# A change to a kernel

A Trainium2 kernel in Tile. Each change is traced through the code before it is run; then its result is given, and at the end why.

## The inputs

From the reference program:

~~~python
D_MODEL = 1024
BATCH = 1
SEQ = 256
DEPTH = 1
CHUNK = 64
D_CONV = D_MODEL
CONV_WIDTH = 31
D_SGU = D_MODEL
SGU_BLOCK = 128
SGU_GROUPS = 8
SGU_GROUP_DIM = D_SGU // SGU_GROUPS
D_IN = 2 * D_CONV + 2 * D_SGU + 2 * D_MODEL
SPLITS = (D_CONV, 2 * D_CONV, 2 * D_CONV + 2 * D_SGU, 2 * D_CONV + 2 * D_SGU + D_MODEL)
N_EXPERTS = 32
TOP_K = 4
D_EXPERT = D_MODEL
SWIGLU_LIMIT = 7.0
SWIGLU_ALPHA = 1.702
MOE_BLOCK = 128
LN_EPS = 1e-5
DEEPNORM_ALPHA = float((2 * DEPTH) ** 0.25)
DEEPNORM_BETA = float((8 * DEPTH) ** -0.25)
kernel_name = "hybrid_conv_sgu_moe_deepnorm_adaln"
_drawn_inputs = setup_inputs
def setup_inputs(seed: int = 0) -> dict:
    key = jax.random.key(seed)
    ks = jax.random.split(key, 32)
    L, D = DEPTH, D_MODEL
    return {
        "x": _normal(ks[0], (BATCH, SEQ, D), 1.0),
        "c": _normal(ks[1], (BATCH, D), 1.0),
        "w_mod": _normal(ks[2], (L, D, 6 * D), 0.5 * D ** -0.5),
        "b_mod": _normal(ks[3], (L, 6 * D), 0.02),
        "w_in": _normal(ks[4], (L, D, D_IN), D ** -0.5),
        "b_in": _normal(ks[5], (L, D_IN), 0.02),
        "conv_w": _normal(ks[6], (L, CONV_WIDTH, D_CONV), CONV_WIDTH ** -0.5),
        "conv_b": _normal(ks[7], (L, D_CONV), 0.02),
        "ln_a_g": 1.0 + _normal(ks[8], (L, D_CONV), 0.05),
        "ln_a_b": _normal(ks[9], (L, D_CONV), 0.02),
        "w_a": _normal(ks[10], (L, D_CONV, D), D_CONV ** -0.5),
        "b_a": _normal(ks[11], (L, D), 0.02),
        "ln_v_g": 1.0 + _normal(ks[12], (L, D_SGU), 0.05),
        "ln_v_b": _normal(ks[13], (L, D_SGU), 0.02),
        "w_s": _normal(ks[14], (L, SGU_GROUPS, SGU_BLOCK, SGU_BLOCK), SGU_BLOCK ** -0.5),
        "b_s": 1.0 + _normal(ks[15], (L, SGU_GROUPS, SGU_BLOCK), 0.1),
        "w_b": _normal(ks[16], (L, D_SGU, D), D_SGU ** -0.5),
        "b_b": _normal(ks[17], (L, D), 0.02),
        "w_out": _normal(ks[18], (L, D, D), DEEPNORM_BETA * D ** -0.5),
        "b_out": _normal(ks[19], (L, D), 0.02),
        "post1_g": 1.0 + _normal(ks[20], (L, D), 0.05),
        "post1_b": _normal(ks[21], (L, D), 0.02),
        "w_router": _normal(ks[22], (L, D, N_EXPERTS), D ** -0.5),
        "b_router": _normal(ks[23], (L, N_EXPERTS), 0.01),
        "w_gu": _normal(ks[24], (L, N_EXPERTS, D, 2 * D_EXPERT), D ** -0.5),
        "b_gu": _normal(ks[25], (L, N_EXPERTS, 2 * D_EXPERT), 0.02),
        "w_dn": _normal(ks[26], (L, N_EXPERTS, D_EXPERT, D), DEEPNORM_BETA * D_EXPERT ** -0.5),
        "b_dn": _normal(ks[27], (L, N_EXPERTS, D), 0.02),
        "post2_g": 1.0 + _normal(ks[28], (L, D), 0.05),
        "post2_b": _normal(ks[29], (L, D), 0.02),
    }
def setup_inputs(seed=0):
    import zlib
    import numpy as np
    out = dict(_drawn_inputs(seed))
    spreads = {}
    factors = {'b_mod': 4.417,
     'b_in': 8.0,
     'conv_b': 8.0,
     'ln_a_g': 24.209,
     'ln_a_b': 49.231,
     'b_a': 36.194,
     'ln_v_g': 25.128,
     'ln_v_b': 53.924,
     'b_s': 7.572,
     'b_b': 39.865,
     'b_out': 8.0,
     'b_router': 31.959,
     'b_gu': 26.384,
     'b_dn': 8.0,
     'post2_b': 2.931}
    for name, (base, spread) in spreads.items():
        noise = np.random.default_rng([zlib.crc32(name.encode()), seed]).standard_normal(out[name].shape)
        drawn = base * np.exp(spread * noise) if base else spread * noise
        out[name] = __import__('jax').numpy.asarray(drawn.astype(out[name].dtype))
    for name, factor in factors.items():
        out[name] = (out[name] * factor).astype(out[name].dtype)
    return out
~~~

## The kernel

This version passes the check below. Parts that the changes do not touch are left out, as marked.

~~~python
from contextlib import ExitStack
import concourse.bass as bass
import concourse.tile as tile
from concourse import mybir
from concourse.bass import ds
from concourse.masks import make_identity
from concourse._compat import with_exitstack
F32 = mybir.dt.float32
F32R = mybir.dt.float32r
I32 = mybir.dt.int32
U32 = mybir.dt.uint32
AF = mybir.ActivationFunctionType
ALU = mybir.AluOpType
ET = mybir.EngineType
PSUM = bass.MemoryType.PSUM
P = 128
T = 256
NT = 2
D = 1024
KC = 8
E = 32
TOPK = 4
TAPS = 31
PADL = TAPS - 1
NJOB = 40
NSTATIC = 31
NMAX = 39
LN_EPS = 1e-5
ALPHA = float(2.0 ** 0.25)
SW_A = 1.702
OFF = 1000.0
C_CONVB, C_LNAG, C_LNAB, C_BA, C_BB, C_LNVG, C_LNVB, C_BIN = 31, 32, 33, 34, 35, 36, 37, 38
NPAR = 44
NAT_V = (0, 2, 3)
NAT_U = (0, 2, 3)
NAT_G = (0, 2, 3)
NAT_B = ()
NAT_A = ()
NAT_O = ()
NAT_E = ()
AHEAD = 2
NSPL = 2
N_RAW, N_HI, N_LO = 4, 9, 5
MANUAL = {ET.DVE}
@with_exitstack
def kernel_body(ctx, tc, a, out):
    nc = tc.nc
    pe, ve, sc, gp, sp = nc.tensor, nc.vector, nc.scalar, nc.gpsimd, nc.sync
    const = ctx.enter_context(tc.tile_pool(name="const", bufs=1))
    rawp = ctx.enter_context(tc.tile_pool(name="rawp", bufs=N_RAW))
    hip = ctx.enter_context(tc.tile_pool(name="hip", bufs=N_HI))
    lop = ctx.enter_context(tc.tile_pool(name="lop", bufs=N_LO))
    a8 = ctx.enter_context(tc.tile_pool(name="a8", bufs=8))
    yap = ctx.enter_context(tc.tile_pool(name="yap", bufs=1))
    sm = ctx.enter_context(tc.tile_pool(name="sm", bufs=2))
    big = ctx.enter_context(tc.tile_pool(name="big", bufs=3, space=PSUM))
    msp = ctx.enter_context(tc.tile_pool(name="msp", bufs=2, space=PSUM))
    mix = ctx.enter_context(ExitStack())
    rows = mix.enter_context(tc.tile_pool(name="rows", bufs=5))
    tmp = mix.enter_context(tc.tile_pool(name="tmpm", bufs=2))
    uid = [0]
    def nm(s):
        uid[0] += 1
        return f"{s}_{uid[0]}"
    def A8(shape, dt=F32, name="a8"):
        return a8.tile(shape, dt, name=nm(name), tag="a8")
    def BIG():
        return big.tile([P, D], F32, name=nm("big"), tag="big")
    def MS():
        return msp.tile([P, 512], F32, name=nm("ms"), tag="ms")
    def ROW(name, n=P):
        return rows.tile([n, D], F32, name=nm(name), tag="row")
    def f(t):
        return t.bitcast(F32)
    def split(src, hi, lo):
        sc.copy(hi, src)
        ve.tensor_tensor(lo, src, f(hi), op=ALU.subtract)
    def raw_tile():
        return rawp.tile([P, 2 * D], F32, name=nm("raw"), tag="raw")
    def bc_ap(ap, n):
        return bass.AP(tensor=ap.tensor, offset=ap.offset, ap=[[0, P], [1, n]])
    def bcast_pair(n0, n1, eng):
        t = A8([P, 2, D], name="pair")
        for i, n in enumerate((n0, n1)):
            eng.dma_start(t[:, i], bc_ap(a[n], D))
        return t
    class Chunk:
        def __init__(self, load, native):
            self.load, self.native = load, native
            self.raw = self.hi = self.lo = None
    chunks = []
    issued = [0]
    def chunk(i):
        while issued[0] <= min(i + AHEAD, len(chunks) - 1):
# ... lines 95 to 97 left out
            if not c.native:
                c.hi, c.lo = [], []
                for q in range(NSPL):
                    n = 2 * D // NSPL
                    hi = hip.tile([P, n], F32R, name=nm("hi"), tag="hi")
                    lo = lop.tile([P, n], F32R, name=nm("lo"), tag="lo")
                    split(c.raw[:, q * n:(q + 1) * n], hi, lo)
                    for o in range(0, n, D):
                        c.hi.append(hi[:, o:o + D])
                        c.lo.append(lo[:, o:o + D])
        return chunks[i]
    def load_rows2(w, c0, ci):
        raw = raw_tile()
        sp.dma_start(raw.rearrange("p (k c) -> p k c", k=2),
                     w[ci * 256:(ci + 1) * 256, c0:c0 + D].rearrange("(k p) c -> p k c", p=P))
        return raw
    seq = {}
    def push_block(key, w, c0, native):
        seq[key] = len(chunks)
        for ci in range(4):
            chunks.append(Chunk(lambda ci=ci: load_rows2(w, c0, ci), ci in native))
    for b, nat in ((1, ()), (0, ()), (3, NAT_V), (2, NAT_U), (5, NAT_G), (4, NAT_G)):
        push_block(("in", b), a["w_in"][0], b * D, nat)
    push_block("b", a["w_b"][0], 0, NAT_B)
    push_block("a", a["w_a"][0], 0, NAT_A)
    push_block("out", a["w_out"][0], 0, NAT_O)
    st = [dict() for _ in range(NMAX)]
    def expert_reg(j):
        if "e" not in st[j]:
            st[j]["e"] = sp.value_load(ints[0:1, j:j + 1], min_val=0, max_val=E - 1)
        return st[j]["e"]
    def load_gu(j, k):
        raw = raw_tile()
        if j == 0:
            src = a["w_gu"][0, 0, k * P:(k + 1) * P]
        else:
            src = a["w_gu"][0, ds(expert_reg(j), 1), k * P:(k + 1) * P].rearrange("o p c -> p (o c)")
        sp.dma_start(raw, src)
        return raw
    def load_dn(j, ci):
        raw = raw_tile()
        if j == 0:
            src = a["w_dn"][0, 0, ci * 256:(ci + 1) * 256].rearrange("(k p) c -> p k c", p=P)
        else:
            src = a["w_dn"][0, ds(expert_reg(j), 1), ci * 256:(ci + 1) * 256].rearrange("o (k p) c -> p (o k) c", p=P)
        sp.dma_start(raw.rearrange("p (k c) -> p k c", k=2), src)
        return raw
    def push_gu(j):
        seq["gu", j] = len(chunks)
        for k in range(KC):
            chunks.append(Chunk(lambda k=k: load_gu(j, k), k in NAT_E))
    def push_dn(j):
        seq["dn", j] = len(chunks)
        for ci in range(4):
            chunks.append(Chunk(lambda ci=ci: load_dn(j, ci), False))
    for j in range(NSTATIC):
        push_gu(j)
        if j:
            push_dn(j - 1)
    push_dn(NSTATIC - 1)
    crow = tmp.tile([KC, P], F32, name="crow", tag="m2")
    sp.dma_start(crow, a["c"][0].rearrange("(k p) -> k p", p=P))
    ident = const.tile([P, P], F32, name="ident")
    make_identity(nc, ident)
    ones = const.tile([P, P], F32, name="ones")
    gp.memset(ones, 1.0)
    csil = tmp.tile([KC, P], F32, name="csil", tag="m2")
    sc.activation(csil, crow, AF.Silu)
    condT = const.tile([P, KC], F32, name="condT")
    pc = MS()
    pe.transpose(pc[:, :KC], csil, ident[:KC, :KC])
    ve.tensor_copy(condT, pc[:, :KC])
    def mod_chunk(part, k):
        raw = raw_tile()
        sp.dma_start(raw, a["w_mod"][0, k * P:(k + 1) * P, part * 2048:(part + 1) * 2048])
        return raw
    def mod_acc(part):
        acc = A8([P, 2048], name="macc")
        gp.memset(acc, 0.0)
        gp.dma_start(acc[0:1], a["b_mod"][0:1, part * 2048:(part + 1) * 2048])
        return acc
    def mod_add(acc, raw, k):
        ve.scalar_tensor_tensor(acc, raw, condT[:, k:k + 1], acc, op0=ALU.mult, op1=ALU.add)
# ... lines 181 to 190 left out
    onesD = const.tile([P, P], F32, name="onesD")
    gp.memset(onesD, 1.0 / D)
    jp = tmp.tile([P, P], F32, name="jp", tag="m2")
    gp.iota(jp, pattern=[[1, P]], base=0, channel_multiplier=-1, allow_small_or_imprecise_dtypes=True)
    iota_s = const.tile([P, P], F32, name="iota_s")
    gp.iota(iota_s, pattern=[[1, P]], base=1, channel_multiplier=0, allow_small_or_imprecise_dtypes=True)
    pio = const.tile([P, 1], F32, name="pio")
    gp.iota(pio, pattern=[[0, 1]], base=0, channel_multiplier=1, allow_small_or_imprecise_dtypes=True)
    eps = const.tile([P, 1], F32, name="eps")
    gp.memset(eps, LN_EPS)
    rep = const.tile([E, P], F32, name="rep")
    gp.iota(rep.rearrange("p (q e) -> p q e", q=4), pattern=[[0, 4], [1, E]], base=0, channel_multiplier=-1,
            allow_small_or_imprecise_dtypes=True)
    gp.tensor_scalar(rep, rep, 0.0, None, op0=ALU.is_equal)
    hmask = const.tile([P, 2], F32, name="hmask")
# ... lines 206 to 208 left out
    triu = const.tile([P, P], F32, name="triu")
    gp.tensor_scalar(triu, jp, 0.0, None, op0=ALU.is_ge)
    strict = const.tile([E, E], F32, name="strict")
    gp.tensor_scalar(strict, jp[:E, :E], 0.0, None, op0=ALU.is_gt)
    dshift = const.tile([P, P], F32, name="dshift")
    gp.tensor_tensor(dshift, jp, jp, op=ALU.mult)
    gp.tensor_scalar(dshift, dshift, 4096.0, None, op0=ALU.is_equal)
    pio1 = const.tile([P, 1], F32, name="pio1")
    gp.tensor_scalar(pio1, pio, OFF + 1.0, None, op0=ALU.add)
    hi64 = const.tile([P, 1], F32, name="hi64")
    gp.tensor_scalar(hi64, pio, 64.0, -64.0, op0=ALU.is_ge, op1=ALU.mult)
    e0 = const.tile([E, 1], F32, name="e0")
    gp.tensor_scalar(e0, pio[:E], 0.0, None, op0=ALU.is_equal)
    iota_j = const.tile([E, NJOB], F32, name="iota_j")
    gp.tensor_scalar(iota_j, iota_s[:E, :NJOB], -1.0, None, op0=ALU.add)
    def ln_stats(src):
        bst = sm.tile([P, 2, 6], F32, name=nm("bst"), tag="bst")
        for i in range(2):
            ve.bn_stats(bst[:, i], src[:, i * 512:(i + 1) * 512])
        mv = sm.tile([P, 2], F32, name=nm("mv"), tag="mv")
        ve.bn_aggr(mv, bst)
        rs = sm.tile([P, 1], F32, name=nm("rs"), tag="rs")
        sc.activation(rs, mv[:, 1:2], AF.Sqrt, bias=eps, scale=1.0)
        ve.reciprocal(rs, rs)
        return mv[:, 0:1], rs
    def ln_plain(dst, src):
        mu, rs = ln_stats(src)
        ve.tensor_scalar(dst, src, mu, rs, op0=ALU.subtract, op1=ALU.mult)
    def ln_affine(dst, src, g, b):
        mu, rs = ln_stats(src)
        ve.scalar_tensor_tensor(dst, src, mu, g, op0=ALU.subtract, op1=ALU.mult)
        ve.scalar_tensor_tensor(dst, dst, rs, b, op0=ALU.mult, op1=ALU.add)
    ps0, ps1 = BIG(), BIG()
    outs = [t_[:, n * 512:(n + 1) * 512] for t_ in (ps0, ps1) for n in range(2)]
    for k in range(KC):
        if k:
            raws.append(mod_chunk(0, k))
        if k == 2:
            for t in range(NT):
                ln_plain(xs[:, t], xs[:, t])
        if k in (1, 3, 5):
            mod_add(acc, raws[k], k)
            continue
        if k == KC - 1:
            for n in range(4):
                pe.matmul(outs[n], lhsT=ones, rhs=acc[:, n * 512:(n + 1) * 512], start=False, stop=False)
        for n in (2, 3, 0, 1):
            pe.matmul(outs[n], lhsT=condT[:, k:k + 1].to_broadcast([P, P]), rhs=raws[k][:, n * 512:(n + 1) * 512],
                      start=k == 0, stop=k == KC - 1)
    for t in range(NT):
        ve.scalar_tensor_tensor(xs[:, t], ps1, 1.0, xs[:, t], op0=ALU.add, op1=ALU.mult)
        ve.tensor_tensor(xs[:, t], xs[:, t], ps0, op=ALU.add)
    hT = A8([P, KC, T], name="hT")
    hT_hi = A8([P, KC, T], F32R, "hThi")
    hT_lo = A8([P, KC, T], F32R, "hTlo")
    for kk in range(KC // 2):
        ps = MS()
        for i in range(2):
            k = kk * 2 + i
            for t in range(NT):
                pe.transpose(ps[:, i * T + t * P:i * T + (t + 1) * P], xs[:, t, k * P:(k + 1) * P], ident)
        k2s = slice(kk * 2, kk * 2 + 2)
        sc.copy(hT[:, k2s].rearrange("p k t -> p (k t)"), ps)
        split(hT[:, k2s], hT_hi[:, k2s], hT_lo[:, k2s])
    par = const.tile([P, KC, NPAR], F32, name="par")
    pt = MS()
    for k in range(KC):
        pe.transpose(pt[:, k * NPAR:(k + 1) * NPAR], prow[:, k * P:(k + 1) * P], ident[:NPAR, :NPAR])
    sc.copy(par, pt[:, :KC * NPAR].rearrange("p (k c) -> p k c", k=KC))
    def bcol(n, c):
        return par[:, n, c:c + 1]
    bgq = []
    def bg_step(budget):
        while bgq and budget > 0:
            cost, fn = bgq.pop(0)
            fn()
            budget -= cost
    def gemm_T(base, af, ahi, alo):
        accs = [BIG(), BIG()]
        for ci in range(4):
            ck = chunk(base + ci)
            for k2 in range(2):
                k = 2 * ci + k2
                for n in range(KC):
                    o = accs[n // 4][:, (n % 4) * T:(n % 4 + 1) * T]
                    s = slice(n * P, (n + 1) * P)
                    b0 = k == 0 and n % 2 == 0
                    b1 = k == KC - 1 and n % 2 == 1
                    if ck.native:
                        pe.matmul(o, lhsT=ck.raw[:, k2 * D + n * P:k2 * D + (n + 1) * P], rhs=af[:, k], start=b0, stop=b1)
                    else:
                        pe.matmul(o, lhsT=ck.hi[k2][:, s], rhs=ahi[:, k], start=b0, stop=False)
                        pe.matmul(o, lhsT=ck.hi[k2][:, s], rhs=alo[:, k], start=False, stop=False)
# ... lines 302 to 304 left out
    def z_block(b):
        return gemm_T(seq["in", b], hT, hT_hi, hT_lo)
    g1, sh2, sc2 = ROW("g1"), ROW("sh2"), ROW("sc2")
    g2c = const.tile([P, D], F32, name="g2c")
    modst = {}
    def mod1_add(k):
        if k == 0:
            modst["a1"] = mod_acc(1)
        mod_add(modst["a1"], mod_chunk(1, k), k)
    def mod1_fin():
        for h, r in enumerate((g1, sh2)):
            for n in range(2):
                ps = MS()
                c = h * D + n * 512
                pe.matmul(ps, lhsT=ones, rhs=modst["a1"][:, c:c + 512], start=True, stop=True)
                sc.copy(r[:, n * 512:(n + 1) * 512], ps)
    def mod_row_half(q, ci):
        raw = raw_tile()
        sp.dma_start(raw.rearrange("p (k c) -> p k c", k=2),
                     a["w_mod"][0, ci * 256:(ci + 1) * 256, q * D:(q + 1) * D].rearrange("(k p) c -> p k c", p=P))
        return raw
    def mod_sc2_add(ci):
        if ci == 0:
            modst["a2"] = ROW("sacc")
            gp.memset(modst["a2"], 0.0)
            gp.dma_start(modst["a2"][0:1], a["b_mod"][0:1, 4 * D:5 * D])
        raw = mod_row_half(4, ci)
        for k2 in range(2):
            mod_add(modst["a2"], raw[:, k2 * D:(k2 + 1) * D], 2 * ci + k2)
    def mod_sc2_fin():
        for n in range(2):
            ps = MS()
            pe.matmul(ps, lhsT=ones, rhs=modst["a2"][:, n * 512:(n + 1) * 512], start=True, stop=True)
            sc.activation(sc2[:, n * 512:(n + 1) * 512], ps, AF.Identity, bias=ones[:, 0:1], scale=1.0)
    def mod_g2(ci):
        if ci == 0:
            modst["g2"] = BIG()
            modst["b2"] = ROW("bg2", 1)
            gp.dma_start(modst["b2"], a["b_mod"][0:1, 5 * D:6 * D])
        pg = modst["g2"]
        raw = mod_row_half(5, ci)
        for k2 in range(2):
            k = 2 * ci + k2
            for n in range(2):
                pe.matmul(pg[:, n * 512:(n + 1) * 512], lhsT=condT[:, k:k + 1].to_broadcast([P, P]),
                          rhs=raw[:, k2 * D + n * 512:k2 * D + (n + 1) * 512], start=k == 0, stop=False)
        if ci == 3:
            for n in range(2):
                pe.matmul(pg[:, n * 512:(n + 1) * 512], lhsT=ones[0:1, :], rhs=modst["b2"][:, n * 512:(n + 1) * 512],
                          start=False, stop=True)
            sc.copy(g2c, pg)
# ... lines 356 to 362 left out
    ya = yap.tile([P, KC, PADL + T], F32, name="ya", tag="ya")
# ... lines 364 to 367 left out
    def conv(n, t0, t1):
        for t in range(t0, t1):
            if t == 0:
                ve.tensor_scalar(cT[:, n], ya[:, n, 0:T], bcol(n, 0), bcol(n, C_CONVB), op0=ALU.mult, op1=ALU.add)
            else:
                ve.scalar_tensor_tensor(cT[:, n], ya[:, n, t:t + T], bcol(n, t), cT[:, n], op0=ALU.mult, op1=ALU.add)
# ... lines 374 to 379 left out
    wsT = rows.tile([P, KC, P], F32, name="wsT", tag="row")
    for h in range(2):
        ps = MS()
# ... lines 383 to 389 left out
        ps = MS()
        pe.matmul(ps, lhsT=ones, rhs=wsT[:, h * 4:h * 4 + 4].rearrange("p g i -> p (g i)"), start=True, stop=True)
# ... lines 392 to 414 left out
    for gg in range(KC // 2):
        ps = MS()
        m2 = tmp.tile([P, 512], F32, name=nm("m2"), tag="m2")
# ... lines 418 to 428 left out
        ve.tensor_tensor(u2, u2, m2, op=ALU.mult)
# ... lines 430 to 442 left out
    rstd = tmp.tile([P, T], F32, name="rstd", tag="m2")
    def lna_mean():
        pm = MS()
        for n in range(KC):
            pe.matmul(pm[:, :T], lhsT=onesD, rhs=cT[:, n], start=n == 0, stop=n == KC - 1)
        for h in range(2):
            hs = slice(h * 4, h * 4 + 4)
            ve.tensor_tensor(cT[:, hs], cT[:, hs], pm[:, None, :T].to_broadcast([P, 4, T]), op=ALU.subtract)
            sc.activation(sq[:, hs], cT[:, hs], AF.Square)
    def lna_var():
        pv = MS()
        for n in range(KC):
            pe.matmul(pv[:, :T], lhsT=onesD, rhs=sq[:, n], start=n == 0, stop=n == KC - 1)
        sc.activation(rstd, pv[:, :T], AF.Sqrt, bias=eps, scale=1.0)
        ve.reciprocal(rstd, rstd)
    def lna_out(h):
        hs = slice(h * 4, h * 4 + 4)
        ve.tensor_tensor(cT[:, hs], cT[:, hs], rstd[:, None, :].to_broadcast([P, 4, T]), op=ALU.mult)
        for n in range(h * 4, h * 4 + 4):
            sc.activation(cT[:, n], cT[:, n], AF.Silu, bias=bcol(n, C_LNAB), scale=bcol(n, C_LNAG))
        split(cT[:, hs], ca_hi[:, hs], ca_lo[:, hs])
    bgq += [(9.0, lna_mean), (9.0, lna_var), (9.0, lambda: lna_out(0)), (9.0, lambda: lna_out(1))]
    z = gemm_T(seq["b"], uT, sb_hi, sb_lo)
    bg_step(100.0)
    bgq += [(2.3, lambda ci=ci: mod_sc2_add(ci)) for ci in range(4)] + [(0.0, mod_sc2_fin)]
    for n in range(KC):
        ve.scalar_tensor_tensor(sgb[:, n], z[n], bcol(n, C_BB), sgb[:, n], op0=ALU.add, op1=ALU.mult)
# ... lines 470 to 472 left out
    for n in range(KC):
        ve.scalar_tensor_tensor(sga[:, n], z[n], bcol(n, C_BA), sga[:, n], op0=ALU.add, op1=ALU.mult)
        if n % 2:
            n2 = slice(n - 1, n + 1)
            ve.tensor_tensor(sga[:, n2], sga[:, n2], sgb[:, n2], op=ALU.add)
            split(sga[:, n2], m_hi[:, n2], m_lo[:, n2])
    yo = [BIG(), BIG()]
    for ci in range(4):
        ck = chunk(seq["out"] + ci)
        for k2 in range(2):
            k = 2 * ci + k2
            for t in range(NT):
                ts_ = slice(t * P, (t + 1) * P)
                for n in range(2):
                    o = yo[t][:, n * 512:(n + 1) * 512]
                    s = slice(n * 512, (n + 1) * 512)
                    if ck.native:
                        pe.matmul(o, lhsT=sga[:, k, ts_], rhs=ck.raw[:, k2 * D + n * 512:k2 * D + (n + 1) * 512],
                                  start=k == 0, stop=k == KC - 1)
                    else:
                        pe.matmul(o, lhsT=m_hi[:, k, ts_], rhs=ck.hi[k2][:, s], start=k == 0, stop=False)
                        pe.matmul(o, lhsT=m_lo[:, k, ts_], rhs=ck.hi[k2][:, s], start=False, stop=False)
                        pe.matmul(o, lhsT=m_hi[:, k, ts_], rhs=ck.lo[k2][:, s], start=False, stop=k == KC - 1)
        bg_step(6.4 if ck.native else 2.6)
    bg_step(100.0)
    bo = ROW("bo")
    gp.dma_start(bo, bc_ap(a["b_out"], D))
    p1 = bcast_pair("post1_g", "post1_b", gp)
    x1 = A8([P, NT, D], name="x1")
    gp.dma_start(x1, a["x"][0].rearrange("(t p) d -> p t d", p=P))
    ve.tensor_tensor(bo, bo, g1, op=ALU.mult)
    for t in range(NT):
        ve.scalar_tensor_tensor(x1[:, t], x1[:, t], ALPHA, bo, op0=ALU.mult, op1=ALU.add)
    h2 = A8([P, NT, D], name="h2")
    h2_hi = A8([P, NT, D], F32R, "h2hi")
    h2_lo = A8([P, NT, D], F32R, "h2lo")
    for t in range(NT):
        ve.tensor_tensor(h2[:, t], yo[t], g1, op=ALU.mult)
        ve.tensor_tensor(x1[:, t], x1[:, t], h2[:, t], op=ALU.add)
        ln_affine(x1[:, t], x1[:, t], p1[:, 0], p1[:, 1])
        ln_affine(h2[:, t], x1[:, t], sc2, sh2)
        split(h2[:, t], h2_hi[:, t], h2_lo[:, t])
    mod_g2(0)
    wr = rows.tile([P, KC, P], F32, name="wr", tag="row")
    gp.memset(wr, 0.0)
    gp.dma_start(wr[:, :, 0:E], a["w_router"][0].rearrange("(k p) e -> p k e", p=P))
    br = const.tile([P, E], F32, name="br")
    gp.dma_start(br, bc_ap(a["b_router"], E))
    h2T = A8([P, KC, T], name="h2T")
    for kk in range(KC // 2):
        ps = MS()
        for i in range(2):
            k = kk * 2 + i
            for t in range(NT):
                pe.transpose(ps[:, i * T + t * P:i * T + (t + 1) * P], h2[:, t, k * P:(k + 1) * P], ident)
        sc.copy(h2T[:, kk * 2:kk * 2 + 2].rearrange("p k t -> p (k t)"), ps)
    pl = MS()
    for t in range(NT):
        for k in range(KC):
# ... lines 532 to 534 left out
    mask = const.tile([P, NT, E], F32, name="mask")
    comb = const.tile([P, NT, E], F32, name="comb")
    for t in range(NT):
        lg = sm.tile([P, E], F32, name=nm("lg"), tag="lg")
        ve.tensor_tensor(lg, pl[:, t * P:t * P + E], br, op=ALU.add)
        v8 = sm.tile([P, 8], F32, name=nm("v8"), tag="v8")
        ve.max(v8, lg)
        i8 = sm.tile([P, 8], U32, name=nm("i8"), tag="i8")
        ve.max_index(i8, v8, lg)
        i8f = sm.tile([P, 8], F32, name=nm("i8f"), tag="i8f")
        ve.tensor_scalar(i8f, i8, 1.0, None, op0=ALU.add)
# ... lines 546 to 548 left out
        ng = sm.tile([P, 1], F32, name=nm("ng"), tag="ng")
        ve.tensor_scalar(ng, v8[:, 0:1], -1.0, None, op0=ALU.mult)
        ex = sm.tile([P, E], F32, name=nm("ex"), tag="ex")
        sc.activation(ex, lg, AF.Exp, bias=ng, scale=1.0)
        su = sm.tile([P, 1], F32, name=nm("su"), tag="su")
        ve.scalar_tensor_tensor(ex, ex, 1.0, mask[:, t], op0=ALU.mult, op1=ALU.mult, accum_out=su)
        ve.reciprocal(su, su)
        ve.tensor_scalar(comb[:, t], ex, su, None, op0=ALU.mult)
    pcn = MS()
    for t in range(NT):
        pe.matmul(pcn[:E, 0:P], lhsT=mask[:, t], rhs=ones, start=t == 0, stop=t == NT - 1)
    cnt = const.tile([E, 1], F32, name="cnt")
    ve.tensor_copy(cnt, pcn[:E, 0:1])
    nj = const.tile([E, 1], F32, name="nj")
    ve.tensor_scalar(nj, cnt, 0.0, e0, op0=ALU.is_gt, op1=ALU.max)
    ve.scalar_tensor_tensor(nj, cnt, float(P), nj, op0=ALU.is_gt, op1=ALU.add)
    pst = MS()
    pe.matmul(pst[:E, 0:P], lhsT=strict, rhs=nj.to_broadcast([E, P]), start=True, stop=True)
    start = const.tile([E, 1], F32, name="start")
# ... lines 568 to 572 left out
    pos = const.tile([P, NT, E], F32, name="pos")
    ve.scalar_tensor_tensor(pos, pr[:, 0:2 * E].rearrange("p (t e) -> p t e", t=NT), OFF, mask, op0=ALU.add, op1=ALU.mult)
    endj = const.tile([E, 1], F32, name="endj")
    ve.tensor_tensor(endj, start, nj, op=ALU.add)
    J = const.tile([E, P], F32, name="J")
    gp.memset(J, 0.0)
    JR = const.tile([E, NJOB], F32R, name="JR")
    ge = sm.tile([E, NJOB], F32, name="ge", tag="ge")
    ve.tensor_scalar(ge, iota_j, start, None, op0=ALU.is_ge)
    ve.scalar_tensor_tensor(J[:, :NJOB], iota_j, endj, ge, op0=ALU.is_lt, op1=ALU.mult)
    rhs = const.tile([E, P], F32, name="jrhs")
    gp.memset(rhs, 0.0)
    bas = sm.tile([E, NJOB], F32, name="bas", tag="ge")
    ve.tensor_scalar(bas, iota_j, start, float(P), op0=ALU.subtract, op1=ALU.mult)
    ve.tensor_tensor(rhs[:, 0:NJOB], bas, J[:, :NJOB], op=ALU.mult)
    ncn = sm.tile([E, NJOB], F32, name="ncn", tag="ge")
# ... lines 589 to 594 left out
    bc = const.tile([P, P], F32, name="bc")
    ve.tensor_copy(bc, pb[:, 0:P])
    base_b = bc[:, 0:NJOB]
    fA = const.tile([P, NJOB], F32, name="fA")
    ve.tensor_scalar(fA, bc[:, NJOB:2 * NJOB], 64.0, None, op0=ALU.is_gt)
    posT = const.tile([E, T], F32R, name="posT")
    combT = const.tile([E, T], F32, name="combT")
    pp = MS()
    for t in range(NT):
        pe.transpose(pp[:E, t * P:(t + 1) * P], pos[:, t], ident)
        pe.transpose(pp[:E, T + t * P:T + (t + 1) * P], comb[:, t], ident)
    ve.tensor_copy(posT, pp[:E, 0:T])
    pj = MS()
    for t in range(NT):
        pe.matmul(pj[:, t * P:(t + 1) * P], lhsT=f(posT)[:, t * P:(t + 1) * P], rhs=J, start=True, stop=True)
    P1 = const.tile([P, NT, NJOB], F32, name="P1")
    PL = const.tile([P, NT, NJOB], F32, name="PL")
    offl = sm.tile([P, NJOB], F32, name="offl", tag="off")
    ve.tensor_scalar(offl, fA, 3936.0, 64.0, op0=ALU.mult, op1=ALU.add)
    for t in range(NT):
        ve.scalar_tensor_tensor(P1[:, t], pj[:, t * P:t * P + NJOB], -OFF, base_b, op0=ALU.add, op1=ALU.subtract)
        ve.tensor_tensor(PL[:, t], P1[:, t], offl, op=ALU.add)
    ints = const.tile([1, 2 * NJOB + 1 + NJOB // 2], I32, name="ints")
# ... lines 618 to 620 left out
    fB = const.tile([P, NJOB], F32, name="fB")
    ve.tensor_scalar(fB, bc[:, NJOB:2 * NJOB], 64.0, None, op0=ALU.is_le)
    tgtA = const.tile([P, NJOB], F32, name="tgtA")
    ve.tensor_scalar(tgtA, base_b, pio1, None, op0=ALU.add)
    tgt = const.tile([P, NJOB], F32, name="tgt")
    ve.scalar_tensor_tensor(tgt, fB, hi64, tgtA, op0=ALU.mult, op1=ALU.add)
    ve.tensor_copy(JR, J[:, :NJOB])
    ve.tensor_copy(combT, pp[:E, T:2 * T])
    mod_g2(2)
    mod_g2(3)
    braw = A8([P, D], name="braw")
    for r in range(4):
        gp.dma_start(braw[r * E:(r + 1) * E], a["b_gu"][0, :, (r % 2) * D:(r % 2 + 1) * D])
    ve.tensor_scalar(braw, braw, hmask[:, 1:2], None, op0=ALU.add)
    bgu = const.tile([P, D], F32R, name="bgu")
    ve.tensor_copy(bgu, braw)
    ve.tensor_tensor(bgu[64:P], braw[64:P], f(bgu)[64:P], op=ALU.subtract)
    pq = MS()
    pe.matmul(pq[:, 0:P], lhsT=rep, rhs=J, start=True, stop=True)
    JQ = const.tile([P, NJOB, 2, 2], F32, name="JQ")
    for h in range(2):
        ve.tensor_scalar(JQ[:, :, h, 0], pq[:, 0:NJOB], hmask[:, h:h + 1], None, op0=ALU.mult)
        ve.tensor_tensor(JQ[:, :, h, 1], JQ[:, :, h, 0], fA, op=ALU.mult)
    bdn = A8([E, D], name="bdn")
    gp.dma_start(bdn, a["b_dn"][0])
    y = A8([P, NT, D], name="y")
    for t in range(NT):
        for n in range(2):
            ps = MS()
            pe.matmul(ps, lhsT=combT[:, t * P:(t + 1) * P], rhs=bdn[:, n * 512:(n + 1) * 512], start=True, stop=True)
            sc.copy(y[:, t, n * 512:(n + 1) * 512], ps)
    mix.close()
    tmp = ctx.enter_context(tc.tile_pool(name="tmp", bufs=2))
    def mm512(outs, lhsT, w, start=False, stop=False):
        for n, o in enumerate(outs):
            pe.matmul(o, lhsT=lhsT, rhs=w[:, n * 512:(n + 1) * 512], start=start, stop=stop)
    def halves(t_):
        return [t_[:, n * 512:(n + 1) * 512] for n in range(2)]
    def gather(p):
        js = [j for j in (2 * p, 2 * p + 1) if j < NMAX]
        oh = tmp.tile([P, NT, 2 * P], F32R, name=nm("oh"), tag="oh", bufs=2)
        ol = tmp.tile([P, NT, 2 * P], F32R, name=nm("ol"), tag="ol", bufs=1)
        S = A8([P, KC, 2, P], F32R, "S")
        for t in range(NT):
            for i, j in enumerate(js):
                gp.tensor_scalar(oh[:, t, i * P:(i + 1) * P], iota_s, P1[:, t, j:j + 1], None, op0=ALU.is_equal)
                gp.tensor_scalar(ol[:, t, i * P:(i + 1) * P], iota_s, PL[:, t, j:j + 1], None, op0=ALU.is_equal)
        for i, j in enumerate(js):
            sel = tmp.tile([P, 2, 2, 64], F32R, name=nm("sel"), tag="sel", bufs=3)
            gp.tensor_copy(sel, JQ[:, j, :, :, None].to_broadcast([P, 2, 2, 64]))
            st[j].update(S=S, i=i, oh=oh, sel=sel.rearrange("p h a s -> p h (a s)"))
        def unit(kk):
            box = []
            def mm():
                box.append(MS())
                for i in range(2):
                    k = kk * 2 + i
                    for q, (hs, o_) in enumerate(((h2_hi, oh), (h2_lo, ol))):
                        for t in range(NT):
                            pe.matmul(box[0][:, i * T:(i + 1) * T], lhsT=hs[:, t, k * P:(k + 1) * P], rhs=o_[:, t],
                                      start=q == 0 and t == 0, stop=q == 1 and t == NT - 1)
            return [mm, lambda: sc.copy(S[:, kk * 2:kk * 2 + 2].rearrange("p k i s -> p (k i s)"), box[0])]
        return [unit(kk) for kk in range(KC // 2)]
    def gather_lo(p):
        S3 = A8([P, KC, 2, P], F32R, "S3")
        for j in (2 * p, 2 * p + 1):
            if j < NMAX:
                st[j]["S3"] = S3
        oh = st[2 * p]["oh"]
        fl = ints[0:1, 2 * NJOB + 1 + p:2 * NJOB + 2 + p]
        rv = nc.values_load(fl, engines=(ET.PE, ET.Activation), min_val=0, max_val=2)
        with tc.If(rv > 0):
            for kk in range(KC // 2):
                ps = MS()
                for i in range(2):
                    k = kk * 2 + i
                    for t in range(NT):
                        pe.matmul(ps[:, i * T:(i + 1) * T], lhsT=h2_lo[:, t, k * P:(k + 1) * P], rhs=oh[:, t],
                                  start=t == 0, stop=t == NT - 1)
                sc.copy(S3[:, kk * 2:kk * 2 + 2].rearrange("p k i s -> p (k i s)"), ps)
    def slot_weights(j, target):
        box = []
        def mm():
            box.append(MS())
            pe.matmul(box[0][:, 0:T], lhsT=JR[:, j:j + 1].to_broadcast([E, P]), rhs=posT, start=True, stop=True)
            pe.matmul(box[0][:, T:2 * T], lhsT=J[:, j:j + 1].to_broadcast([E, P]), rhs=combT, start=True, stop=True)
        def out_():
            st[j]["ohT"] = ohT = tmp.tile([P, T], F32, name=nm("ohT"), tag="ohT", bufs=3)
            sc.mul(ohT, box[0][:, T:2 * T], 1.0 / SW_A)
            ve.scalar_tensor_tensor(ohT, box[0][:, 0:T], target[:, j:j + 1], ohT, op0=ALU.is_equal, op1=ALU.mult)
        return [mm, out_]
    def gate_up_out(s):
        s["g"] = g = yap.tile([P, 2 * D], F32, name=nm("g"), tag="ya")
        for n in range(2):
            sc.copy(g[:, n * D:(n + 1) * D], s["ps"][n])
    waiting, active = [], []
    def tick():
        for u_ in active:
            u_.pop(0)()
        active[:] = [u_ for u_ in active if u_]
    def begin():
        if waiting and not active:
            u_ = waiting.pop(0)
            u_.pop(0)()
            if u_:
                active.append(u_)
    def flush():
        while waiting or active:
            tick()
            begin()
    def flush_active():
        while active:
            tick()
    def run_gu(j):
        s = st[j]
        s["ps"] = [BIG(), BIG()]
        S, i = s["S"], s["i"]
        outs = [halves(t_) for t_ in s["ps"]]
        todo = []
        for k in range(KC):
            ck = chunk(seq["gu", j] + k)
            tick()
            todo.append((k, ck))
            for h in range(2):
                if ck.native:
                    mm512(outs[h], f(S)[:, k, i], ck.raw[:, h * D:(h + 1) * D], start=k == 0)
                else:
                    mm512(outs[h], S[:, k, i], ck.hi[h], start=k == 0)
            if not ck.native:
                for h in range(2):
                    mm512(outs[h], S[:, k, i], ck.lo[h])
            begin()
            if k % 2 == 0:
                continue
            with tc.If(s["a"] > 0):
                for kk, ck in todo:
                    for h in range(2):
                        if ck.native:
                            mm512(outs[h], f(s["S3"])[:, kk, i], ck.raw[:, h * D:(h + 1) * D])
                        else:
                            mm512(outs[h], s["S3"][:, kk, i], ck.hi[h])
            todo = []
        for h in range(2):
            mm512(outs[h], s["sel"][:, h], bgu, stop=True)
        active.append([lambda: gate_up_out(s)])
    def swiglu_in(pss, x):
        r = slice(x * 64, x * 64 + 64)
        gt = tmp.tile([P, 4, 64], F32, name=nm("gt"), tag="gt", bufs=2)
        ut = tmp.tile([P, 4, 64], F32, name=nm("ut"), tag="ut", bufs=1)
        ve.tensor_scalar(gt, pss[0][:, :, r], 7.0, None, op0=ALU.min)
        sc.activation(gt, gt, AF.Silu, scale=SW_A)
        ve.tensor_scalar(ut, pss[1][:, :, r], 8.0, -6.0, op0=ALU.min, op1=ALU.max)
        return gt, ut
    def swiglu_out(dst, gu):
        dst = gu[0] if dst is None else dst
        ve.tensor_tensor(dst, gu[1], gu[0], op=ALU.mult)
        return dst
    def to_channels(g, rhs_, hh):
        pss = []
        for part in range(2):
            ps = MS()
            for i in range(4):
                c = part * KC + hh * 4 + i
                pe.matmul(ps[:, i * P:(i + 1) * P], lhsT=g[:, c * P:(c + 1) * P], rhs=rhs_, start=True, stop=True)
            pss.append(ps.rearrange("p (c s) -> p c s", c=4))
        return pss
    def fold_units(j):
        s = st[j]
        def unit(hh):
            c4 = slice(hh * 4, hh * 4 + 4)
            box = []
            def mm():
                if hh == 0:
                    s["Sd"] = A8([P, 2, KC, P], F32R, "Sd")
                    s["fold"] = fold = tmp.tile([P, P], F32, name=nm("fold"), tag="fold")
                    gp.tensor_scalar(fold, dshift, fB[:, j:j + 1], None, op0=ALU.mult)
                    gp.tensor_tensor(fold, fold, ident, op=ALU.add)
                box.append(to_channels(s["g"], s["fold"], hh))
            def act1():
                box.append(swiglu_in(box[0], 0))
            def act2():
                Sd = s["Sd"]
                act = swiglu_out(None, box[1])
                sc.copy(Sd[:, 0, c4, 0:64], act)
                ve.tensor_tensor(Sd[:, 0, c4, 64:P], act, f(Sd)[:, 0, c4, 0:64], op=ALU.subtract)
                with tc.If(s["av"] > 0):
                    act = swiglu_out(None, swiglu_in(box[0], 1))
                    sc.copy(Sd[:, 1, c4, 0:64], f(Sd)[:, 0, c4, 64:P])
                    sc.copy(Sd[:, 0, c4, 64:P], act)
                    ve.tensor_tensor(Sd[:, 1, c4, 64:P], act, f(Sd)[:, 0, c4, 64:P], op=ALU.subtract)
            return [mm, act1, act2]
        return [unit(hh) for hh in range(2)]
    def run_dn(j):
        s = st[j]
        pd = BIG()
        outs = halves(pd)
        Sd = s["Sd"]
        todo = []
        for ci in range(4):
            ck = chunk(seq["dn", j] + ci)
            tick()
            for h in range(2):
                k = 2 * ci + h
                todo.append((k, ck.hi[h]))
                mm512(outs, Sd[:, 0, k], ck.hi[h], start=k == 0)
                if k < KC - 1:
                    mm512(outs, Sd[:, 0, k], ck.lo[h])
            begin()
            if ci % 2 == 0:
                continue
            with tc.If(s["a"] > 0):
                for k, hi in todo:
                    mm512(outs, Sd[:, 1, k], hi)
            todo = []
        mm512(outs, Sd[:, 0, KC - 1], ck.lo[1], stop=True)
        active.append([lambda: dn_out(s, pd)])
    def dn_out(s, pd):
        s["ob"] = tmp.tile([P, D], F32, name=nm("ob"), tag="ob", bufs=2)
        sc.copy(s["ob"], pd)
    def scatter_units(js):
        def unit(t, n):
            yy = y[:, t, n * 512:(n + 1) * 512]
            box = []
            def mm():
                box.append(MS())
                for i, j in enumerate(js):
                    pe.matmul(box[0], lhsT=st[j]["ohT"][:, t * P:(t + 1) * P], rhs=st[j]["ob"][:, n * 512:(n + 1) * 512],
                              start=i == 0, stop=i == len(js) - 1)
            return [mm, lambda: ve.tensor_tensor(yy, yy, box[0], op=ALU.add)]
        return [unit(t, n) for t in range(NT) for n in range(2)]
    def flags(j):
        fl = ints[0:1, NJOB + 1 + j:NJOB + 2 + j]
        st[j]["a"] = pe.value_load(fl, min_val=0, max_val=1)
        st[j]["av"] = nc.values_load(fl, engines=(ET.DVE, ET.Activation), min_val=0, max_val=1)
    with tc.manual_schedule(engines=MANUAL):
        waiting += gather(0)
        flush()
        gather_lo(0)
        unsc = []
        for j in range(NSTATIC):
            flags(j)
            if j:
                waiting += fold_units(j - 1)
            if j % 2 == 1 and j + 1 < NSTATIC:
                waiting += gather((j + 1) // 2)
            if j % 2 == 0 and j:
                waiting += scatter_units(unsc)
                unsc = []
            if j:
                waiting.append(slot_weights(j - 1, tgt))
            run_gu(j)
            if j == 0:
                flush()
                continue
            if j % 2 == 1 and j + 1 < NSTATIC:
                flush_active()
                gather_lo((j + 1) // 2)
            run_dn(j - 1)
            unsc.append(j - 1)
        flush()
        last = NSTATIC - 1
        p2 = bcast_pair("post2_g", "post2_b", gp)
        waiting += fold_units(last) + [slot_weights(last, tgt)]
        if len(unsc) > 1:
            waiting += scatter_units(unsc)
            unsc = []
        flush()
        run_dn(last)
        waiting += scatter_units(unsc + [last])
        flush()
    def tail_job(j):
        s = st[j]
        oh = tmp.tile([P, NT, 2 * P], F32R, name=nm("oh"), tag="oh", bufs=2)
        for t in range(NT):
            for h in range(2):
                gp.tensor_scalar(oh[:, t, h * P:(h + 1) * P], iota_s, P1[:, t, j:j + 1], None, op0=ALU.is_equal)
        S = A8([P, KC, 2 * P], F32, "St")
        for kk in range(KC // 2):
            ps = MS()
            for i in range(2):
                k = kk * 2 + i
                for q, hs in enumerate((h2_hi, h2_lo)):
                    for t in range(NT):
                        pe.matmul(ps[:, i * T:(i + 1) * T], lhsT=hs[:, t, k * P:(k + 1) * P], rhs=oh[:, t],
                                  start=q == 0 and t == 0, stop=q == 1 and t == NT - 1)
            sc.copy(S[:, kk * 2:kk * 2 + 2].rearrange("p k s -> p (k s)"), ps)
        s["ps"] = [BIG(), BIG()]
        outs = [halves(t_) for t_ in s["ps"]]
        for k in range(KC):
            raw = load_gu(j, k)
            for h in range(2):
                mm512(outs[h], S[:, k, 0:P], raw[:, h * D:(h + 1) * D], start=k == 0)
        sel = tmp.tile([P, 2, 2, 64], F32R, name=nm("sel"), tag="sel", bufs=3)
        gp.tensor_copy(sel, JQ[:, j, :, 0:1, None].to_broadcast([P, 2, 2, 64]))
        for h in range(2):
            mm512(outs[h], sel[:, h].rearrange("p a s -> p (a s)"), bgu, stop=True)
        gate_up_out(s)
        aT = A8([P, KC, P], F32, "aT")
        for hh in range(2):
            pss = to_channels(s["g"], ident, hh)
            for x in range(2):
                swiglu_out(aT[:, hh * 4:hh * 4 + 4, x * 64:x * 64 + 64], swiglu_in(pss, x))
        pd = BIG()
        for ci in range(4):
            raw = load_dn(j, ci)
            for k2 in range(2):
                k = ci * 2 + k2
                mm512(halves(pd), aT[:, k], raw[:, k2 * D:(k2 + 1) * D], start=k == 0, stop=k == KC - 1)
        s["ob"] = tmp.tile([P, D], F32, name=nm("ob"), tag="ob", bufs=2)
        sc.copy(s["ob"], pd)
        waiting.append(slot_weights(j, tgtA))
        waiting.extend(scatter_units([j]))
        flush()
    njr = nc.values_load(ints[0:1, NJOB:NJOB + 1], min_val=0, max_val=NMAX)
    for j in range(NSTATIC, NMAX):
        with tc.If(njr > j):
            tail_job(j)
    for t in range(NT):
        ve.tensor_tensor(y[:, t], y[:, t], g2c, op=ALU.mult)
        ve.scalar_tensor_tensor(y[:, t], x1[:, t], ALPHA, y[:, t], op0=ALU.mult, op1=ALU.add)
        ln_affine(y[:, t], y[:, t], p2[:, 0], p2[:, 1])
        sp.dma_start(out[0, t * P:(t + 1) * P], y[:, t])
_INS = ["x", "c", "w_mod", "b_mod", "w_in", "b_in", "conv_w", "conv_b", "ln_a_g", "ln_a_b", "w_a", "b_a",
        "ln_v_g", "ln_v_b", "w_s", "b_s", "w_b", "b_b", "w_out", "b_out", "post1_g", "post1_b",
        "w_router", "b_router", "w_gu", "b_gu", "w_dn", "b_dn", "post2_g", "post2_b"]
def kernel(**inputs):
    import numpy as _np
    import concourse.bacc as _bacc
    import concourse.tile as _tile
    from concourse.bass_utils import run_bass_kernel_spmd as _run
    nc = _bacc.Bacc("TRN2", target_bir_lowering=False, num_devices=1)
    arrays, args = {}, {}
    for name in _INS:
        v = _np.ascontiguousarray(inputs[name])
        arrays[f"in_{name}_dram"] = v
        args[name] = nc.dram_tensor(f"in_{name}_dram", v.shape, mybir.dt.from_np(v.dtype), kind="ExternalInput").ap()
    o = nc.dram_tensor("out_0_dram", (1, T, D), F32, kind="ExternalOutput").ap()
    with _tile.TileContext(nc) as tc:
        kernel_body(tc, args, o)
    r = _run(nc, [arrays], core_ids=[0])
    return r.results[0]["out_0_dram"]
~~~

## The check

Each version is built for the chip and then run in the instruction-level simulator with its race detector on. The run must end, and the outputs must be finite and agree with the reference within bounds. A version can fail by a data race, a semaphore race, a deadlock, NaN or inf, wrong values, a read of memory that it has not written, or a refusal by the build. The simulator fills memory that was never written with NaN and refuses most reads of bytes that still belong to an earlier tile. Tile gives a tile its slot at its first write; tiles of one tag take their slots in the order in which the code first writes them, while other ready work may be reordered; a deadlock over slots is found when the kernel is built.

## Change 1, to the kernel above

~~~diff
--- before.py
+++ after.py
@@ -25,6 +25,8 @@
 NJOB = 40
 NSTATIC = 31
 NMAX = 39
+GATED = (NSTATIC - 3) // 2 * 2 - 1
+TAIL_JOBS = ((31, 32), (33, 34), (35, 36), (37, 38))
 LN_EPS = 1e-5
 ALPHA = float(2.0 ** 0.25)
 SW_A = 1.702
@@ -39,6 +41,7 @@
 NAT_O = ()
 NAT_E = ()
 AHEAD = 2
+MOD_DVE = (1, 3)
 NSPL = 2
 N_RAW, N_HI, N_LO = 4, 9, 5
 MANUAL = {ET.DVE}
@@ -121,7 +124,7 @@
     push_block("b", a["w_b"][0], 0, NAT_B)
     push_block("a", a["w_a"][0], 0, NAT_A)
     push_block("out", a["w_out"][0], 0, NAT_O)
-    st = [dict() for _ in range(NMAX)]
+    st = [dict(gated=j >= GATED) for j in range(NMAX)]
     def expert_reg(j):
         if "e" not in st[j]:
             st[j]["e"] = sp.value_load(ints[0:1, j:j + 1], min_val=0, max_val=E - 1)
@@ -238,6 +241,17 @@
         mu, rs = ln_stats(src)
         ve.scalar_tensor_tensor(dst, src, mu, g, op0=ALU.subtract, op1=ALU.mult)
         ve.scalar_tensor_tensor(dst, dst, rs, b, op0=ALU.mult, op1=ALU.add)
+    def ln_sum(dst, p_, q_, g, b, junk):
+        s1 = sm.tile([P, 1], F32, name=nm("s1"), tag="s1")
+        ve.scalar_tensor_tensor(dst, p_, 1.0, q_, op0=ALU.mult, op1=ALU.add, accum_out=s1)
+        ve.tensor_scalar(s1, s1, -1.0 / D, None, op0=ALU.mult)
+        s2 = sm.tile([P, 1], F32, name=nm("s2"), tag="s2")
+        sc.activation(junk, dst, AF.Square, bias=s1, scale=1.0, accum_out=s2)
+        rs = sm.tile([P, 1], F32, name=nm("rs"), tag="rs")
+        sc.activation(rs, s2, AF.Sqrt, bias=eps, scale=1.0 / D)
+        ve.reciprocal(rs, rs)
+        ve.scalar_tensor_tensor(dst, dst, s1, g, op0=ALU.add, op1=ALU.mult)
+        ve.scalar_tensor_tensor(dst, dst, rs, b, op0=ALU.mult, op1=ALU.add)
     ps0, ps1 = BIG(), BIG()
     outs = [t_[:, n * 512:(n + 1) * 512] for t_ in (ps0, ps1) for n in range(2)]
     for k in range(KC):
@@ -246,7 +260,7 @@
         if k == 2:
             for t in range(NT):
                 ln_plain(xs[:, t], xs[:, t])
-        if k in (1, 3, 5):
+        if k in MOD_DVE:
             mod_add(acc, raws[k], k)
             continue
         if k == KC - 1:
@@ -508,10 +522,11 @@
     h2_lo = A8([P, NT, D], F32R, "h2lo")
     for t in range(NT):
         ve.tensor_tensor(h2[:, t], yo[t], g1, op=ALU.mult)
-        ve.tensor_tensor(x1[:, t], x1[:, t], h2[:, t], op=ALU.add)
-        ln_affine(x1[:, t], x1[:, t], p1[:, 0], p1[:, 1])
-        ln_affine(h2[:, t], x1[:, t], sc2, sh2)
-        split(h2[:, t], h2_hi[:, t], h2_lo[:, t])
+        ln_sum(x1[:, t], h2[:, t], x1[:, t], p1[:, 0], p1[:, 1], h2[:, t])
+        mu, rs = ln_stats(x1[:, t])
+        ve.scalar_tensor_tensor(h2[:, t], x1[:, t], mu, sc2, op0=ALU.subtract, op1=ALU.mult)
+        ve.scalar_tensor_tensor(h2[:, t], h2[:, t], rs, sh2, op0=ALU.mult, op1=ALU.add)
+        sc.copy(h2_hi[:, t], h2[:, t])
     mod_g2(0)
     wr = rows.tile([P, KC, P], F32, name="wr", tag="row")
     gp.memset(wr, 0.0)
@@ -641,14 +656,11 @@
     for h in range(2):
         ve.tensor_scalar(JQ[:, :, h, 0], pq[:, 0:NJOB], hmask[:, h:h + 1], None, op0=ALU.mult)
         ve.tensor_tensor(JQ[:, :, h, 1], JQ[:, :, h, 0], fA, op=ALU.mult)
+    for t in range(NT):
+        ve.tensor_tensor(h2_lo[:, t], h2[:, t], f(h2_hi)[:, t], op=ALU.subtract)
     bdn = A8([E, D], name="bdn")
     gp.dma_start(bdn, a["b_dn"][0])
     y = A8([P, NT, D], name="y")
-    for t in range(NT):
-        for n in range(2):
-            ps = MS()
-            pe.matmul(ps, lhsT=combT[:, t * P:(t + 1) * P], rhs=bdn[:, n * 512:(n + 1) * 512], start=True, stop=True)
-            sc.copy(y[:, t, n * 512:(n + 1) * 512], ps)
     mix.close()
     tmp = ctx.enter_context(tc.tile_pool(name="tmp", bufs=2))
     def mm512(outs, lhsT, w, start=False, stop=False):
@@ -836,18 +848,41 @@
         active.append([lambda: dn_out(s, pd)])
     def dn_out(s, pd):
         s["ob"] = tmp.tile([P, D], F32, name=nm("ob"), tag="ob", bufs=2)
-        sc.copy(s["ob"], pd)
+        if s["gated"]:
+            ve.tensor_tensor(s["ob"], pd, g2c, op=ALU.mult)
+        else:
+            sc.copy(s["ob"], pd)
+    bstf = const.tile([P, NT, 2, 6], F32, name="bstf")
     def scatter_units(js):
+        fin = js[0] >= NSTATIC - 1
         def unit(t, n):
             yy = y[:, t, n * 512:(n + 1) * 512]
             box = []
+            def add():
+                ve.tensor_tensor(yy, yy, box[0], op=ALU.add)
+                if fin:
+                    ve.bn_stats(bstf[:, t, n], yy)
             def mm():
                 box.append(MS())
                 for i, j in enumerate(js):
                     pe.matmul(box[0], lhsT=st[j]["ohT"][:, t * P:(t + 1) * P], rhs=st[j]["ob"][:, n * 512:(n + 1) * 512],
                               start=i == 0, stop=i == len(js) - 1)
-            return [mm, lambda: ve.tensor_tensor(yy, yy, box[0], op=ALU.add)]
+            return [mm, add]
         return [unit(t, n) for t in range(NT) for n in range(2)]
+    def start_units():
+        def unit(t, n):
+            box = []
+            def mm():
+                box.append(MS())
+                pe.matmul(box[0], lhsT=combT[:, t * P:(t + 1) * P], rhs=bdn[:, n * 512:(n + 1) * 512],
+                          start=True, stop=True)
+            return [mm, lambda: sc.copy(y[:, t, n * 512:(n + 1) * 512], box[0])]
+        return [unit(t, n) for t in range(NT) for n in range(2)]
+    def gate_units():
+        def unit(t):
+            ve.tensor_tensor(y[:, t], y[:, t], g2c, op=ALU.mult)
+            ve.scalar_tensor_tensor(y[:, t], x1[:, t], ALPHA, y[:, t], op0=ALU.mult, op1=ALU.add)
+        return [[lambda t=t: unit(t)] for t in range(NT)]
     def flags(j):
         fl = ints[0:1, NJOB + 1 + j:NJOB + 2 + j]
         st[j]["a"] = pe.value_load(fl, min_val=0, max_val=1)
@@ -857,15 +892,17 @@
         flush()
         gather_lo(0)
         unsc = []
+        last = NSTATIC - 1
         for j in range(NSTATIC):
             flags(j)
-            if j:
-                waiting += fold_units(j - 1)
+            waiting += fold_units(j - 1) if j else start_units()
             if j % 2 == 1 and j + 1 < NSTATIC:
                 waiting += gather((j + 1) // 2)
             if j % 2 == 0 and j:
                 waiting += scatter_units(unsc)
                 unsc = []
+                if j == GATED + 1:
+                    waiting += gate_units()
             if j:
                 waiting.append(slot_weights(j - 1, tgt))
             run_gu(j)
@@ -875,18 +912,16 @@
             if j % 2 == 1 and j + 1 < NSTATIC:
                 flush_active()
                 gather_lo((j + 1) // 2)
+            if j == last:
+                flush()
+                waiting += fold_units(last)
             run_dn(j - 1)
             unsc.append(j - 1)
-        flush()
-        last = NSTATIC - 1
+        flush_active()
         p2 = bcast_pair("post2_g", "post2_b", gp)
-        waiting += fold_units(last) + [slot_weights(last, tgt)]
-        if len(unsc) > 1:
-            waiting += scatter_units(unsc)
-            unsc = []
-        flush()
+        waiting += [slot_weights(last, tgt)] + scatter_units(unsc)
         run_dn(last)
-        waiting += scatter_units(unsc + [last])
+        waiting += scatter_units([last])
         flush()
     def tail_job(j):
         s = st[j]
@@ -926,20 +961,26 @@
             for k2 in range(2):
                 k = ci * 2 + k2
                 mm512(halves(pd), aT[:, k], raw[:, k2 * D:(k2 + 1) * D], start=k == 0, stop=k == KC - 1)
-        s["ob"] = tmp.tile([P, D], F32, name=nm("ob"), tag="ob", bufs=2)
-        sc.copy(s["ob"], pd)
+        dn_out(s, pd)
         waiting.append(slot_weights(j, tgtA))
         waiting.extend(scatter_units([j]))
         flush()
     njr = nc.values_load(ints[0:1, NJOB:NJOB + 1], min_val=0, max_val=NMAX)
-    for j in range(NSTATIC, NMAX):
-        with tc.If(njr > j):
-            tail_job(j)
-    for t in range(NT):
-        ve.tensor_tensor(y[:, t], y[:, t], g2c, op=ALU.mult)
-        ve.scalar_tensor_tensor(y[:, t], x1[:, t], ALPHA, y[:, t], op0=ALU.mult, op1=ALU.add)
-        ln_affine(y[:, t], y[:, t], p2[:, 0], p2[:, 1])
-        sp.dma_start(out[0, t * P:(t + 1) * P], y[:, t])
+    for js in TAIL_JOBS:
+        with tc.If(njr > js[0]):
+            for j in js:
+                tail_job(j)
+    for t in range(NT):
+        mv = sm.tile([P, 2], F32, name=nm("mv"), tag="mv")
+        ve.bn_aggr(mv, bstf[:, t])
+        rs = sm.tile([P, 1], F32, name=nm("rs"), tag="rs")
+        sc.activation(rs, mv[:, 1:2], AF.Sqrt, bias=eps, scale=1.0)
+        ve.reciprocal(rs, rs)
+        ve.scalar_tensor_tensor(y[:, t], y[:, t], mv[:, 0:1], p2[:, 0], op0=ALU.subtract, op1=ALU.mult)
+        for n in range(2):
+            ns = slice(n * 512, (n + 1) * 512)
+            ve.scalar_tensor_tensor(y[:, t, ns], y[:, t, ns], rs, p2[:, 1, ns], op0=ALU.mult, op1=ALU.add)
+            sp.dma_start(out[0, t * P:(t + 1) * P, ns], y[:, t, ns])
 _INS = ["x", "c", "w_mod", "b_mod", "w_in", "b_in", "conv_w", "conv_b", "ln_a_g", "ln_a_b", "w_a", "b_a",
         "ln_v_g", "ln_v_b", "w_s", "b_s", "w_b", "b_b", "w_out", "b_out", "post1_g", "post1_b",
         "w_router", "b_router", "w_gu", "b_gu", "w_dn", "b_dn", "post2_g", "post2_b"]
~~~

### Trace

1. Hunks in order.
- Constants: `GATED` = (31-3)//2*2-1 = 27; `TAIL_JOBS` pairs 31 to 38; `MOD_DVE` = (1, 3).
- `st[j]["gated"]` is true for j >= 27.
- New `ln_sum`: sm tags s1, s2, rs, and two `accum_out` operands.
- k = 5 of the modulation moves from DVE to PE (`ps0`, `ps1`).
- Post-1 LN goes through `ln_sum`. `h2_hi` is still written here; the `h2_lo` write moves to just before `bdn`.
- The `y` seed moves into `start_units`, and `bdn` lives longer (tag a8).
- `dn_out` multiplies by `g2c` for gated jobs. `bstf` is new and written by the scatter adds. `gate_units` is new.
- The end of the static loop is reordered (tags ms, big, ob, ohT, a8, ya).
- The tail runs in pairs; the final LN reads `bstf`; the output DMA goes in halves.

2. Modulation. k = 0 has `start`, k = 7 has `stop`; k = 5 now takes the PE branch with `start=False`. Each of k = 0..7 is counted once: 1 and 3 through `acc`, the others in PSUM. The sum is unchanged.

3. `ln_sum(x1, h2, x1, g, b, h2)`. The first line writes x1 = h2*1 + x1 in place, and `s1` gets the row sum. The same form, `op1=ALU.add` aside, appears in the router with `op1=ALU.mult` and `accum_out=su`, where the result is used as a sum. Does the accumulator's operation follow `op1`? If it does, add gives a sum; if it is fixed, it is the sum the router needs. Both readings give the row sum. `s1` becomes -mean. `Square` with `bias=s1` accumulates the sum of (x-mean)² into `s2`; ScalarE's accumulator output adds along the free dimension. `junk` = h2[:, t] is dead by then and is rewritten by `scalar_tensor_tensor(h2[:, t], x1[:, t], mu, sc2...)`. `Sqrt` with `scale=1.0 / D` and `bias=eps` gives the standard deviation. All operands are SBUF at partition 0.

4. Is `h2_lo` written before its first read? It is first read in `gather(0)`, after `mix.close()`, and the new subtraction stands before that. It reads `h2`, so `h2` now lives until there. The a8 slots around that point hold p1 (dead after step 3), x1, h2, h2_hi, h2T (dead after `pl`), braw, h2_lo and bdn: at most 8. `h2_lo` is declared before `h2T` and `braw` but written after them; the slot comes at first write, so that order is the code's write order.

5. a8 in the loop. At j = 0: x1, h2_hi, h2_lo, bdn, S(0), S3(0), then y = 7; h2 and braw are released. `bdn` dies after the four start units. At odd j: x1, h2_hi, h2_lo, y, S(p), S3(p), Sd(j-1), S(p+1) = 8. S3(p+1) comes after `run_gu(j)`, when S(p) and S3(p) are free. At the end: the last gather is p = 15 at j = 29, so h2_hi and h2_lo stay only for the tail. After `run_gu(30)` the slots hold x1 (released after the gate), h2_hi, h2_lo, y, Sd(29), Sd(30), p2 = 7.

6. Are the start units ordered against the `y` adds? They run during `run_gu(0)`, one per trip: `begin()` issues mm at trip k, and `tick()` at k+1 issues the copy. All four finish by k = 4. The first scatter is queued at j = 2.

7. Is gating applied exactly once per job? `unsc` gains j-1 after `run_dn(j - 1)`. At j = 2 the scatter is [0]; at j = 4 it is [1, 2]; at j = 28 it is [25, 26]. `j == GATED + 1` = 28 queues `gate_units` right behind that scatter. `begin()` starts a unit only when `active` is empty, so the four adds of [25, 26] precede both gate units. Jobs 0..26 and the bias seed get `y * g2c + ALPHA * x1`. At j = 30 the scatter is [27, 28], then [29], then [30], all with `gated` true. `ob` is [slots, D] and `g2c` is the same row on all partitions (`condT...to_broadcast([P, P])` as lhsT), so gating before the scatter is linear. `dn_out` reads one PSUM input, which is legal on VectorE.

8. Queue capacity at j = 28. `waiting` holds fold(27) (2 units of 3 steps), 4 scatters, 2 gates and slot_weights(27): 9 units against 8 begins in `run_gu` and 4 in `run_dn`. `dn_out(26)` sits in `active` and runs at the first tick, before scatter [25, 26]. Fold units: begin at k = 0, act1 at k = 1, act2 and the next begin at k = 2, done at k = 4, so Sd(27) is complete before `run_dn(27)`. Scatters begin at k = 4, 5, 6, 7. `run_dn` ci = 0 ticks the last add and `gate_up_out(28)`, then begins gate 0. A one-step unit leaves `active` empty; ci = 1 begins gate 1, ci = 2 begins slot_weights(27), ci = 3 ticks its `out_`. The queue drains exactly. `ob(27)` is written at the next tick, after the readers of ob(25), so `bufs=2` suffices.

9. End of the loop, j = 30. The queue has fold(29), scatter [27, 28] and slot_weights(29); `flush()` drains them and runs `gate_up_out(30)`, whose "ya" slot was freed by fold(29). So `s["g"]` exists before `fold_units(30)`. In `run_dn(29)`: ci 0 begins unit 0, ci 1 act1, ci 2 act2 and begins unit 1, ci 3 act1. `flush_active()` runs act2 and `dn_out(29)`. Does unit 1 deadlock on ms? It holds both ms slots only until act2, and `run_dn` uses `big` alone. Sd(30) is whole before `run_dn(last)`, and ob(29) exists before scatter [29]. In `run_dn(30)`: slot_weights(30), then three scatter units begin. In the final `flush()` the first tick runs the pending add and `dn_out(30)`, then the fourth unit of [29] and the four of [30]. ob holds 29 and 30; ohT holds 29 and 30 of 3.

10. `bstf`. `fin = js[0] >= 30` is false for [29] and true for [30] and every tail job. Scatter [30] is unconditional and covers all four (t, n), each after the last add on that slice, so `bn_aggr(mv, bstf[:, t])` never reads unwritten bytes. A tail job overwrites the stats after its own add. Each input is 512 wide and `bstf[:, t]` is [P, 2, 6], the layout of `bst`. The `const` pool is allocated a new tile after `mix.close()`, 96 bytes per partition.

11. Tail pairs. With njr = 32, job 32 runs although it is empty. `J[:, 32]` is zero, so `pj` = 0 and P1 = -1000 - base matches no `iota_s` value; `ohT` compares 0 with `tgtA` of 1001 and above and gives zero weights. The expert index in `ints` is written in lines left out, so its value for an empty job is not traced; the static loop already runs jobs up to 30 regardless of the count. Two jobs in one `If` run serially, each ending in `flush()`. Job 38 stays below NJOB = 40.

12. Final stage: (y-mean)*g, then *rs + b per half, each DMA reading the half just written. The bodies of `chunk` and `gemm_T` are partly left out and are not touched.

13. Weighing. No fault follows from the printed lines. The riskiest new access is `bn_aggr(mv, bstf[:, t])`, closed by `waiting += scatter_units([last])` with `fin` true, and next the gate order, closed by `if waiting and not active`. A slot deadlock in the reordered ending remains possible but step 9 finds no cycle. The version is expected to pass.

Verdict before the run: it passes the check (chance of passing: 77 in 100).

### Result

The version passed the check.

## Why change 1 passed

A near version deadlocked:

~~~text
DeadlockException: Deadlock detected!
Tile St_3233_16718 (needed by I-16712, BassTileConditionalBlock from kernel.py::966) is waiting for a slot of tag 'a8' of pool 'a8' (bufs=8); only 4 of that tag's slots are held (by h2hi_255_2391, h2lo_256_2392, pair_3080_15957, y_304_2649), but this control-flow block can't start until as many are free as its body uses.
If the tiles on a line above must be live at the same time, raise bufs= for their tag or give some of them another tag.
  line 995, in kernel: with _tile.TileContext(nc) as tc:
~~~

From that version to this one (the hunks that bear on the fault; 5 others are left out):

~~~diff
--- before.py
+++ after.py
@@ -26,5 +26,6 @@
 NSTATIC = 31
 NMAX = 39
-TAIL_JOBS = ((31,), (32, 33), (34, 35, 36, 37, 38))
+GATED = (NSTATIC - 3) // 2 * 2 - 1
+TAIL_JOBS = ((31, 32), (33, 34), (35, 36), (37, 38))
 LN_EPS = 1e-5
 ALPHA = float(2.0 ** 0.25)
~~~

The weakest place is the tail's demand on tag a8. The message states the rule: a control-flow block "can't start until as many are free as its body uses". Each `tail_job` allocates two a8 tiles, `S = A8([P, KC, 2 * P], F32, "St")` and `aT = A8([P, KC, P], F32, "aT")`. At the tail, 4 of the 8 slots are held, by h2hi, h2lo, pair (`p2`) and y, so 4 are free.

The near version had `TAIL_JOBS = ((31,), (32, 33), (34, 35, 36, 37, 38))`. Its last `tc.If` holds five jobs, 10 a8 tiles, and needs more than 4 free slots, so the build stopped at `St_3233_16718`. The message's line number is shared by all three blocks, but only the five-job one can ask for more than 4 slots, since one job needs 2 and two jobs at most 4. The tile's number agrees: `nm` gives each `tail_job` 43 names with `St` the second, and 22 names fall between `p2` and the first tail job in the ending as printed here, so 3080 + 22 + 3 * 43 + 2 = 3233 is job 34, the first of the five.

The line that keeps this version right is `TAIL_JOBS = ((31, 32), (33, 34), (35, 36), (37, 38))`: at most 4 tiles a block against 4 free slots. That margin needs `x1` released before the tail. The kernel before the change read `x1` after the tail, leaving 3 free slots for single-job blocks of 2 tiles; here its last read comes earlier. How the builder counts a body's use exactly is not run.

On a chip. No chip run of this version is shown, and a pass in the simulator leaves that open.

The trace in hindsight. The pass was reached without the deciding check. Step 11 closed the pairs on "Two jobs in one `If` run serially, each ending in `flush()`" and never counted slots. The block must have its slots free at entry: 4 a8 tiles against 4 free. Step 13 named `bstf` as riskiest and placed the slot doubt in the reordered static ending; the near version shows it lay in the tail blocks. One count is false: step 5 lists `x1` among 7 tiles held after `run_gu(30)`, but its last read is in `gate_units`, which run at j = 28, so `x1` is already released and the count is 6. That error is on the safe side, and the same release gives the tail its fourth free slot. The counts of steps 7, 8 and 9 recount as written. The result settles the ending's deadlock doubt and the `accum_out` sum of step 3 for the simulator. Step 11 rested on left-out lines for the expert index of an empty job; whether a tail block executed is not shown.

To carry over. When a change groups more work under one `tc.If`, take each tag that has a tile live across the block that the body does not use (here `a8`, with `p2`), count the tiles of that tag that the body allocates and compare that with `bufs` minus the tiles of that tag that stay live across the block.
